# A change to a kernel

A Trainium2 kernel in Tile for eight cores. Each change is traced through the code before it is run; then its result is given, and at the end why.

## The inputs

From the reference program:

~~~python
D_MODEL = 1024
BATCH = 1
SEQ = 2048
DEPTH = 1
HEAD_DIM = 64
HEADS_PER_GROUP = 8
DILATION_GROUPS = ((128, 1), (512, 4), (2048, 16))
N_GROUPS = len(DILATION_GROUPS)
ATTN_QKV_WIDTH = N_GROUPS * HEADS_PER_GROUP * HEAD_DIM
ATTN_OUT_WIDTH = HEADS_PER_GROUP * HEAD_DIM
BAND_BLOCK = 128
ROPE_THETA = 10000.0
LRU_WIDTH = 1024
LRU_BLOCKS = 16
LRU_BLOCK_WIDTH = LRU_WIDTH // LRU_BLOCKS
CONV_WIDTH = 4
LRU_C = 8.0
N_BRANCHES = 2
SPLIT_SIZES = (ATTN_QKV_WIDTH, ATTN_QKV_WIDTH, ATTN_QKV_WIDTH, ATTN_OUT_WIDTH,
               LRU_WIDTH, LRU_WIDTH, N_BRANCHES * D_MODEL)
IN_WIDTH = sum(SPLIT_SIZES)
SPLIT_POINTS = [int(v) for v in np.cumsum(SPLIT_SIZES)[:-1]]
DEEPNORM_ALPHA = (2.0 * DEPTH) ** 0.25
DEEPNORM_BETA = (8.0 * DEPTH) ** -0.25
LN_EPS = 1e-5
NEG_INF = -1e30
kernel_name = "hybrid_dilated_attn_rglru_deepnorm"
~~~

The reference program's inputs, by name, type and shape, before any split over the cores:

~~~text
x: bfloat16 [1, 2048, 1024]
w_in: bfloat16 [1, 1024, 9216]
b_in: bfloat16 [1, 9216]
conv_w: bfloat16 [1, 4, 1024]
conv_b: bfloat16 [1, 1024]
lru_wr: bfloat16 [1, 16, 64, 64]
lru_br: bfloat16 [1, 1024]
lru_wi: bfloat16 [1, 16, 64, 64]
lru_bi: bfloat16 [1, 1024]
lru_lambda: bfloat16 [1, 1024]
w_attn_proj: bfloat16 [1, 512, 1024]
w_lru_proj: bfloat16 [1, 1024, 1024]
w_out: bfloat16 [1, 1024, 1024]
b_out: bfloat16 [1, 1024]
ln_gain: bfloat16 [1, 1024]
ln_bias: bfloat16 [1, 1024]
~~~

## The kernel

This version passes the check below.

~~~python
import numpy as np
import ml_dtypes
from concourse import mybir
import concourse.bass as bass
from concourse.kernels.custom_comms.mesh import tile_mesh_allgather_device, tile_mesh_alltoall_device
from concourse.libnrt import PhysicalAddress, get_dma_mask_from_physical, logical_to_physical_core_id
GRP = [list(range(8))]
BF = mybir.dt.bfloat16
F32 = mybir.dt.float32
A = mybir.AluOpType
AF = mybir.ActivationFunctionType
AX = mybir.AxisListType
S = 2048
HS = 1024
NB = ml_dtypes.bfloat16
ALPHA = 2.0 ** 0.25
MESH = ("core_a", "core_b", "hbm")
def input_shard_spec():
    return {
        "lru_wr": (None, MESH, None, None),
        "lru_wi": (None, MESH, None, None),
        "conv_w": (None, None, MESH),
        "conv_b": (None, MESH),
        "lru_br": (None, MESH),
        "lru_bi": (None, MESH),
        "lru_lambda": (None, MESH),
    }
def _tables():
    j = np.arange(32, dtype=np.float64)
    inv = (10000.0 ** (-(j.astype(np.float32)) / np.float32(32))).astype(np.float32)
    ang = np.arange(S, dtype=np.float32)[None, :] * inv[:, None]
    cos = np.cos(ang.astype(np.float64))
    sin = np.sin(ang.astype(np.float64))
    p = np.arange(128)
    cosT = cos[p % 32]
    sinT = sin[p % 32] * np.where((p % 64) < 32, -1.0, 1.0)[:, None]
    NEG = -1e30
    q = np.arange(128)[:, None]
    k = np.arange(128)[None, :]
    prev = np.where(q <= k, 0.0, NEG)
    diag = np.where(q >= k, 0.0, NEG)
    qi = (np.arange(128) % 64)[:, None]
    m2a = np.where(qi >= np.arange(64)[None, :], 0.0, NEG)
    m2b = np.where(qi + 64 >= k, 0.0, NEG)
    mask = np.concatenate([prev, diag, m2a, m2b], axis=1)
    ident = np.eye(128)
    return cosT.astype(NB), sinT.astype(NB), mask.astype(NB), ident.astype(NB)
class Weave:
    def __init__(self):
        self.i = 0
        self.side = []
    def add(self, gen, n, start, end):
        self.side.append([gen, n, 0, start, end])
    def drain(self, gen):
        for s in self.side:
            if s[0] is gen:
                for _ in gen:
                    pass
                s[2] = s[1]
    def tick(self):
        for s in list(self.side):
            gen, n, done, a, b = s
            want = n * min(1.0, max(0.0, (self.i - a) / (b - a)))
            while s[2] < want:
                try:
                    if next(gen) == "wait":
                        break
                    s[2] += 1
                except StopIteration:
                    s[2] = n + 10 ** 6
    def finish(self):
        for s in self.side:
            for _ in s[0]:
                pass
def kernel(tc, ins, outs):
    nc = tc.nc
    out = outs[0]
    cosT, sinT, maskT, identT = _tables()
    cos_d = nc.inline_tensor(cosT, name="cos_tab")
    sin_d = nc.inline_tensor(sinT, name="sin_tab")
    mask_d = nc.inline_tensor(maskT, name="mask_tab")
    id_d = nc.inline_tensor(identT, name="id_tab")
    pid = nc.sync.partition_id()
    pida = nc.scalar.partition_id()
    w_in = ins["w_in"][0]
    b_in = ins["b_in"][0]
    x = ins["x"][0]
    from contextlib import ExitStack
    with ExitStack() as st:
        P = st.enter_context(tc.sbuf_pool(name="per", bufs=1))
        W2 = st.enter_context(tc.sbuf_pool(name="w2", bufs=2))
        W3 = st.enter_context(tc.sbuf_pool(name="w3", bufs=3))
        PS = st.enter_context(tc.psum_pool(name="ps", bufs=2))
        DR = st.enter_context(tc.tile_pool(name="dr", bufs=1, space=bass.MemoryType.DRAM))
        BIG = st.enter_context(tc.sbuf_pool(name="big", bufs=10))
        st.enter_context(tc.manual_schedule(engines={mybir.EngineType.SP, mybir.EngineType.Pool}))
        dma = nc.sync.dma_start
        adma = nc.scalar.dma_start
        gdma = nc.gpsimd.dma_start
        xown = P.tile([128, 2, 1024], BF, name="xown")
        ident = P.tile([128, 128], BF, name="ident")
        Wm = P.tile([128, 8, 896], BF, name="Wm")
        brow = P.tile([29, 128], BF, name="brow")
        bnat = P.tile([128, 256], BF, name="bnat")
        mask = P.tile([128, 448], BF, name="mask")
        bd = P.tile([128, 2, 128], BF, name="bd")
        xo = P.tile([128, 2, 8, 128], BF, name="xo")
        wqk = w_in[:, 0:3072].rearrange("(k p) (t g c) -> p t g k c", p=128, t=2, g=3)
        wvv = w_in[:, 3072:5120].rearrange("(k p) (g c) -> p g k c", p=128, g=4)
        wug = w_in[:, 5120:7168].rearrange("(k p) (g c) -> p g k c", p=128, g=2)
        bqk = b_in[0:3072].rearrange("(t g c) -> t g c", t=2, g=3)
        def wload(eng, dst, n, src, after=None):
            w = src.shape[3]
            for g in range(n):
                d = eng(out=Wm[:, :, dst + g * w:dst + (g + 1) * w], in_=src[:, g])
                if after is not None:
                    tc.add_manual_dep(d.ins, after.ins.name,
                                      mybir.DependencyInfo(mybir.DependencyClass.Sync, mybir.DependencyReason.DATA),
                                      reason="gather first")
        dma(out=ident[:], in_=id_d[:])
        dma(out=xown[:, 0, :], in_=x[bass.ds(pid * 128, 128), :])
        wload(dma, 0, 2, wqk[:, 0, 0:2, :, bass.ds(pid * 64, 64)])
        wload(dma, 128, 2, wqk[:, 1, 0:2, :, bass.ds(pid * 64, 64)])
        adma(out=brow[0:2, :].rearrange("t (g c) -> t g c", g=2), in_=bqk[:, 0:2, bass.ds(pida * 64, 64)])
        for t in range(2):
            adma(out=brow[2:3, t * 64:(t + 1) * 64], in_=bqk[t:t + 1, 2, bass.ds(pida * 64, 64)])
        adma(out=brow[3:5, :], in_=b_in[5120:7168].rearrange("(g c) -> g c", g=2)[:, bass.ds(pida * 128, 128)])
        adma(out=brow[13:29, :], in_=b_in[7168:9216].rearrange("(t p) -> t p", p=128))
        adma(out=brow[9:13, :], in_=ins["conv_w"][0])
        for c, nm in ((5, "conv_b"), (6, "lru_br"), (7, "lru_bi"), (8, "lru_lambda")):
            adma(out=brow[c:c + 1, :], in_=ins[nm][:, :])
        adma(out=bnat[:].rearrange("p (g c) -> p g c", g=4),
             in_=b_in[3072:5120].rearrange("(g c) -> g c", g=4)[:, bass.ds(pida * 64, 64)].partition_broadcast(128))
        nc.vector.memset(bd[:], 0.0)
        for i, nm in enumerate(("lru_wr", "lru_wi")):
            for b in range(2):
                adma(out=bd[b * 64:(b + 1) * 64, i, b * 64:(b + 1) * 64], in_=ins[nm][0, b])
        hstate = P.tile([128, 1], F32, name="hstate")
        nc.vector.memset(hstate[:], 0.0)
        VN = P.tile([128, 16, 4, 65], BF, name="VN")
        nc.gpsimd.memset(VN[:, :, :, 64:65], 1.0)
        uraw = P.tile([128, 3 + S], BF, name="uraw")
        nc.gpsimd.memset(uraw[:, 0:3], 0.0)
        X = [[BIG.tile([128, 8, 4, 128], BF, name="big") for kh in range(2)] for h in range(2)]
        def own_transposed(h):
            pt = PS.tile([128, 1024], BF, name="tr")
            for k in range(8):
                nc.tensor.transpose(pt[:, k * 128:(k + 1) * 128], xown[:, h, k * 128:(k + 1) * 128], ident[:])
            nc.vector.tensor_copy(xo[:, h, 0:4, :].rearrange("p k t -> p (k t)"), pt[:, 0:512])
            last = nc.vector.tensor_copy(xo[:, h, 4:8, :].rearrange("p k t -> p (k t)"), pt[:, 512:1024])
            with tc.collective(replica_groups=GRP, shared_outs=[X[h][0][:], X[h][1][:]], sems=2, stream=f"x{h}") as cc:
                for kh in range(2):
                    inc = cc.remote_dma_broadcast_einops(
                        X[h][kh][:].rearrange("p r k t -> p r (k t)"),
                        xo[:, h, kh * 4:kh * 4 + 4, :].rearrange("p k t -> p (k t)"),
                        remote_sem=cc.sems[kh], repeat="R p f -> S p R f")
                for kh in range(2):
                    cc.wait_inc(cc.sems[kh], inc, acquire=[X[h][kh][:]])
            return last
        evac0 = own_transposed(0)
        cosb, sinb = [], []
        def load_tab(eng, h):
            cos = W2.tile([128, HS], BF, name="cos", bufs=1)
            sin = W2.tile([128, HS], BF, name="sin", bufs=1)
            eng(out=cos[:], in_=cos_d[:, h * HS:(h + 1) * HS])
            eng(out=sin[:], in_=sin_d[:, h * HS:(h + 1) * HS])
            cosb.append(cos)
            sinb.append(sin)
        wload(dma, 640, 1, wvv[:, 0:1, :, bass.ds(pid * 64, 64)], after=evac0)
        wload(dma, 704, 3, wvv[:, 1:4, :, bass.ds(pid * 64, 64)])
        load_tab(dma, 0)
        def load_mid():
            wload(dma, 384, 2, wug[:, :, :, bass.ds(pid * 128, 128)])
        def load_late():
            dma(out=xown[:, 1, :], in_=x[bass.ds(pid * 128 + HS, 128), :])
            dma(out=mask[:], in_=mask_d[:])
            wload(dma, 256, 2, wqk[:, :, 2, :, bass.ds(pid * 64, 64)])
        ptb = PS.tile([128, 1024], BF, name="tr")
        nc.tensor.transpose(ptb[:, 0:29], brow[:], ident[0:29, 0:29])
        bcol = P.tile([128, 29], F32, name="bcol")
        nc.vector.tensor_copy(bcol[:], ptb[:, 0:29])
        hb = P.tile([128, 29], F32, name="hb")
        nc.vector.tensor_scalar(out=hb[:], in0=bcol[:], scalar1=0.5, scalar2=None, op0=A.mult)
        sp = P.tile([128, 6], F32, name="sp")
        nc.scalar.activation(sp[:, 0:1], bcol[:, 8:9], AF.Abs)
        nc.scalar.activation(sp[:, 1:2], sp[:, 0:1], AF.Exp, scale=-1.0)
        nc.scalar.activation(sp[:, 2:3], sp[:, 1:2], AF.Ln, bias=1.0)
        nc.vector.tensor_scalar(out=sp[:, 3:4], in0=bcol[:, 8:9], scalar1=-1.0, scalar2=0.0, op0=A.mult, op1=A.max)
        nc.vector.tensor_tensor(out=sp[:, 3:4], in0=sp[:, 3:4], in1=sp[:, 2:3], op=A.add)
        nc.vector.tensor_scalar(out=sp[:, 4:5], in0=sp[:, 3:4], scalar1=4.0, scalar2=None, op0=A.mult)
        nc.vector.tensor_scalar(out=sp[:, 5:6], in0=sp[:, 3:4], scalar1=-4.0, scalar2=None, op0=A.mult)
        QT = P.tile([128, S], BF, name="QT")
        KT = P.tile([128, S], BF, name="KT")
        Q2 = P.tile([64, S], BF, name="Q2")
        K2 = P.tile([64, S], BF, name="K2")
        V1 = P.tile([128, 4, 4, 65], BF, name="V1")
        V2 = P.tile([128, 16, 65], BF, name="V2")
        scrV = DR.tile([2, S, 65], BF, name="scrV")
        gatD = [DR.tile([7, 128, 1024], BF, name=f"gat{h}") for h in range(2)]
        scrO1 = DR.tile([S, 34], F32, name="scrO1")
        scrO2 = DR.tile([S, 34], F32, name="scrO2")
        wg = [BIG.tile([128, 8, 512], BF, name="big") for c in range(4)]
        WV = Weave()
        bulk = []
        later = []
        ready = set()
        def tick():
            WV.i += 1
            if bulk and WV.i >= 7:
                o, i_ = bulk.pop(0)
                dma(out=o, in_=i_)
            for f in list(later):
                if f[0] <= WV.i:
                    later.remove(f)
                    f[1]()
            WV.tick()
        SG, GA = {}, {}
        def mm_T(ps, h, ti, c, ks):
            for k in ks:
                nc.tensor.matmul(ps[:].rearrange("p (r t) -> p r t", r=4), Wm[:, k, ti * 128:(ti + 1) * 128],
                                 X[h][k // 4][:, c * 4:c * 4 + 4, k % 4, :], start=(k == 0), stop=(k == 7))
        def new_mm():
            return PS.tile([128, 512], F32, name="mm", bufs=3)
        def rope_start(h, ti, raw):
            rot = W2.tile([128, HS], BF, name="rot")
            for b in range(2):
                dma(out=rot[b * 64:b * 64 + 32, :], in_=raw[b * 64 + 32:b * 64 + 64, :])
                dma(out=rot[b * 64 + 32:b * 64 + 64, :], in_=raw[b * 64:b * 64 + 32, :])
            def fin():
                t0 = h * HS
                cos, sin = cosb[h], sinb[h]
                t1 = W2.tile([128, HS], BF, name="t1", bufs=1)
                nc.vector.tensor_tensor(out=t1[:], in0=raw[:], in1=cos[:], op=A.mult)
                nc.vector.tensor_tensor(out=rot[:], in0=rot[:], in1=sin[:], op=A.mult)
                if ti < 2:
                    d = (QT, KT)[ti]
                    nc.vector.tensor_tensor(out=d[:, t0:t0 + HS], in0=t1[:], in1=rot[:], op=A.add)
                else:
                    nc.vector.tensor_tensor(out=Q2[:, t0:t0 + HS], in0=t1[0:64], in1=rot[0:64], op=A.add)
                    nc.vector.tensor_tensor(out=K2[:, t0:t0 + HS], in0=t1[64:128], in1=rot[64:128], op=A.add)
                if ti > 0:
                    ready.add(("qk" if ti == 1 else "q2", h))
            later.append((WV.i + 2, fin))
        def evac_raw(raw, ti, c, ps):
            nc.scalar.activation(raw[:, c * 512:(c + 1) * 512], ps[:], AF.Identity, bias=bcol[:, ti:ti + 1])
        def new_raw():
            return W2.tile([128, HS], BF, name="raw", bufs=2)
        def proj_qk(h, ti):
            raw = new_raw()
            for c in range(2):
                ps = new_mm()
                mm_T(ps, h, ti, c, range(8))
                evac_raw(raw, ti, c, ps)
                if c == 1:
                    rope_start(h, ti, raw)
                tick()
        def proj_first():
            raws = [new_raw(), new_raw()]
            pss = {}
            todo = [(0, 0), (0, 1), (1, 0)]
            for t in todo:
                pss[t] = new_mm()
                mm_T(pss[t], 0, t[0], t[1], range(4))
            for t in todo:
                mm_T(pss[t], 0, t[0], t[1], range(4, 8))
                evac_raw(raws[t[0]], t[0], t[1], pss[t])
                if t == (0, 1):
                    rope_start(0, 0, raws[0])
                    load_mid()
                tick()
            ps = new_mm()
            mm_T(ps, 0, 1, 1, range(8))
            evac_raw(raws[1], 1, 1, ps)
            rope_start(0, 1, raws[1])
            load_late()
            tick()
        def proj_u(h):
            t0 = h * HS
            for c in range(2):
                ps = new_mm()
                mm_T(ps, h, 3, c, range(8))
                nc.scalar.activation(uraw[:, 3 + t0 + c * 512:3 + t0 + (c + 1) * 512], ps[:], AF.Identity,
                                     bias=bcol[:, 3:4])
                tick()
        def proj_g(h):
            sg = W2.tile([128, HS], BF, name="sg")
            tg = W2.tile([128, HS], BF, name="tg", bufs=1)
            SG[h] = sg
            for c in range(2):
                sl = slice(c * 512, (c + 1) * 512)
                ps = new_mm()
                mm_T(ps, h, 4, c, range(8))
                nc.scalar.activation(sg[:, sl], ps[:], AF.Identity, bias=bcol[:, 4:5])
                nc.scalar.activation(tg[:, sl], ps[:], AF.Tanh, bias=hb[:, 4:5], scale=0.5)
                if c == 1:
                    def fin():
                        nc.vector.tensor_scalar(out=tg[:], in0=tg[:], scalar1=0.5, scalar2=0.5, op0=A.mult, op1=A.add)
                        nc.vector.tensor_tensor(out=sg[:], in0=sg[:], in1=tg[:], op=A.mult)
                        ready.add(("g", h))
                    later.append((WV.i + 2, fin))
                tick()
        def proj_v(h):
            t0 = h * HS
            bn = bnat[:].rearrange("p (g d) -> p g d", g=4)
            for t in range(8):
                ps = new_mm()
                for k in range(8):
                    nc.tensor.matmul(ps[:, 0:256], X[h][k // 4][:, t, k % 4, :], Wm[:, k, 640:896],
                                     start=(k == 0), stop=(k == 7))
                nc.vector.tensor_tensor(out=VN[:, h * 8 + t, :, 0:64], in0=ps[:, 0:256].rearrange("p (g d) -> p g d", g=4),
                                        in1=bn, op=A.add)
                if t % 2 == 1:
                    if t == 7:
                        for g in (1, 2):
                            gdma(out=scrV[g - 1, t0:t0 + HS, :].rearrange("(t p) f -> p t f", p=128),
                                 in_=VN[:, h * 8:h * 8 + 8, g, :])
                        for n in range(2 * h, 2 * h + 2):
                            gdma(out=V1[:, n, :, :], in_=scrV[0, n * 512:(n + 1) * 512, :].rearrange("(m r) f -> m r f", r=4))
                        gdma(out=V2[h * 64:(h + 1) * 64, :, :], in_=scrV[1, t0:t0 + HS, :].rearrange("(i r) f -> i r f", r=16))
                        ga = W2.tile([128, 8, 64], BF, name="ga")
                        GA[h] = ga
                        graw = VN[:, h * 8:h * 8 + 8, 3, 0:64]
                        nc.scalar.activation(ga[:], graw, AF.Tanh, scale=0.5)
                        def fin():
                            nc.vector.tensor_scalar(out=ga[:], in0=ga[:], scalar1=0.5, scalar2=0.5, op0=A.mult, op1=A.add)
                            nc.vector.tensor_tensor(out=ga[:], in0=ga[:], in1=graw, op=A.mult)
                            ready.add(("v", h))
                        later.append((WV.i + 2, fin))
                    tick()
        RL, RA = {}, {}
        def lru(h):
            while ("g", h) not in ready:
                yield "wait"
            snd = W2.tile([128, 8, 128], BF, name="sndl", bufs=1)
            sg = SG[h]
            ch = []
            a2s = W2.tile([128, 2, 512], F32, name="f1024", bufs=1)
            for c in range(2):
                t0 = h * HS + c * 512
                acc = W2.tile([128, 512], F32, name="a_", bufs=2)
                uc = W2.tile([128, 512], BF, name="uc")
                nc.vector.tensor_scalar(out=acc[:], in0=uraw[:, t0:t0 + 512], scalar1=bcol[:, 9:10], scalar2=bcol[:, 5:6],
                                        op0=A.mult, op1=A.add)
                for j in range(1, 4):
                    o = acc if j < 3 else uc
                    nc.vector.scalar_tensor_tensor(out=o[:], in0=uraw[:, t0 + j:t0 + j + 512], scalar=bcol[:, 9 + j:10 + j],
                                                   op0=A.mult, in1=acc[:], op1=A.add)
                yield
                tr = W2.tile([128, 512], F32, name="tr_", bufs=1)
                ti = W2.tile([128, 512], BF, name="ti_")
                for i, d in ((0, tr), (1, ti)):
                    ps = new_mm()
                    nc.tensor.matmul(ps[:], bd[:, i, :], uc[:], start=True, stop=True)
                    nc.scalar.activation(d[:], ps[:], AF.Tanh, bias=hb[:, 6 + i:7 + i], scale=0.5)
                a = acc
                a2 = a2s[:, c]
                nc.scalar.activation(a[:], tr[:], AF.Exp, bias=sp[:, 5:6], scale=sp[:, 5:6])
                nc.scalar.activation(tr[:], tr[:], AF.Tanh, bias=sp[:, 4:5], scale=sp[:, 4:5])
                nc.scalar.activation(a2, a[:], AF.Square)
                yield
                nc.vector.scalar_tensor_tensor(out=ti[:], in0=ti[:], scalar=1.0, op0=A.add, in1=uc[:], op1=A.mult)
                nc.vector.scalar_tensor_tensor(out=a2, in0=a2, scalar=1.0, op0=A.add, in1=tr[:], op1=A.mult)
                ch.append((a, a2, ti))
            yield
            mus = []
            for c in range(2):
                a, a2, ti = ch[c]
                mu = W2.tile([128, 512], BF, name="uc")
                nc.scalar.activation(mu[:], a2, AF.Sqrt, scale=0.25)
                mus.append(mu)
            yield
            for c in range(2):
                a, a2, ti = ch[c]
                nc.vector.tensor_tensor(out=ti[:], in0=mus[c][:], in1=ti[:], op=A.mult)
                hh = W2.tile([128, 512], BF, name="hh", bufs=1)
                nc.vector.tensor_tensor_scan(out=hh[:], data0=a[:], data1=ti[:], initial=hstate[:, 0:1], op0=A.mult, op1=A.add)
                nc.vector.tensor_copy(hstate[:], hh[:, 511:512])
                nc.vector.tensor_tensor(out=snd[:, c * 4:(c + 1) * 4, :].rearrange("p a b -> p (a b)"), in0=hh[:],
                                        in1=sg[:, c * 512:(c + 1) * 512], op=A.mult)
                yield
            rcv = W2.tile([128, 8, 128], BF, name="rcvl")
            tile_mesh_alltoall_device(tc, rcv[:], snd[:], replica_groups=GRP, stream=f"l{h}")
            RL[h] = rcv
        def attention(h):
            t0 = h * HS
            OC = W2.tile([128, 3, 8, 34], F32, name="OC", bufs=1)
            O12 = W2.tile([128, 2, 8, 34], F32, name="O12", bufs=1)
            QTr = QT[:].rearrange("p (m r) -> p r m", r=4)
            KTr = KT[:].rearrange("p (m r) -> p r m", r=4)
            Q2r = Q2[:].rearrange("p (m r) -> p r m", r=16)
            K2r = K2[:].rearrange("p (m r) -> p r m", r=16)
            class Unit:
                def __init__(u, blocks, dst, post=None):
                    u.blocks, u.dst, u.post = blocks, dst, post
                    u.off = [sum(b[0] for b in blocks[:i]) for i in range(len(blocks) + 1)]
                def s1(u):
                    sps = PS.tile([128, 512], F32, name="S", bufs=2)
                    sm = W3.tile([128, 512], F32, name="Sm", bufs=2)
                    u.pb = W3.tile([128, 512], BF, name="Pb", bufs=2)
                    for i, b in enumerate(u.blocks):
                        b[2](sps[:, u.off[i]:u.off[i + 1]])
                    for i, b in enumerate(u.blocks):
                        sl = slice(u.off[i], u.off[i + 1])
                        nc.vector.tensor_tensor_reduce(out=sm[:, sl], in0=sps[:, sl], in1=b[1], op0=A.add, op1=A.min,
                                                       scale=-0.125, scalar=1e30, accum_out=u.dst[:, i, 32:33])
                    for i, b in enumerate(u.blocks):
                        sl = slice(u.off[i], u.off[i + 1])
                        nc.scalar.activation(u.pb[:, sl], sm[:, sl], AF.Exp, bias=u.dst[:, i, 32:33], scale=-1.0)
                def s2(u):
                    n = u.off[-1]
                    kw = min(128, u.blocks[0][0])
                    pt = PS.tile([128, 1024], BF, name="tr")
                    for c in range(n // kw):
                        nc.tensor.transpose(pt[0:kw, c * 128:(c + 1) * 128], u.pb[:, c * kw:(c + 1) * kw], ident[:])
                    u.pts = W3.tile([128, 512], BF, name="pts", bufs=2)
                    n = n // kw * 128
                    nc.vector.tensor_copy(u.pts[0:kw, 0:n], pt[0:kw, 0:n])
                def s3(u):
                    nb = len(u.blocks)
                    ops = PS.tile([128, 512], F32, name="O", bufs=1)
                    kw = min(128, u.blocks[0][0])
                    for i, b in enumerate(u.blocks):
                        b[3](ops[:, i * 65:(i + 1) * 65],
                             [u.pts[0:kw, c * 128:(c + 1) * 128] for c in range(u.off[i] // kw, u.off[i + 1] // kw)])
                    o3 = ops[:, 0:nb * 65].rearrange("p (b f) -> p b f", f=65)
                    nc.scalar.copy(u.dst[:, :, 0:32].bitcast(BF), o3[:, :, 0:64])
                    nc.scalar.copy(u.dst[:, :, 33:34], o3[:, :, 64:65])
                    if u.post:
                        u.post()
            def blk01(g, n, r):
                k0 = 0 if n == 0 else n - 1
                def score(o):
                    if g == 0:
                        nc.tensor.matmul(o, QT[0:64, n * 128:(n + 1) * 128], KT[0:64, k0 * 128:(n + 1) * 128], start=True, stop=True)
                    else:
                        nc.tensor.matmul(o, QTr[64:128, r, n * 128:(n + 1) * 128], KTr[64:128, r, k0 * 128:(n + 1) * 128],
                                         start=True, stop=True)
                def pv(o, pts):
                    ks = [n] if n == 0 else [n - 1, n]
                    for i, kb in enumerate(ks):
                        v = VN[:, kb, 0, :] if g == 0 else V1[:, kb, r, :]
                        nc.tensor.matmul(o, pts[i], v, start=(i == 0), stop=(i == len(ks) - 1))
                return (128, mask[:, 128:256], score, pv) if n == 0 else (256, mask[:, 0:256], score, pv)
            def blk2(r8):
                w = 64 * (h + 1)
                def score(o):
                    for rr in range(2):
                        r = rr * 8 + r8
                        nc.tensor.matmul(o[rr * 64:(rr + 1) * 64], Q2r[:, r, h * 64:(h + 1) * 64], K2r[:, r, 0:w],
                                         start=True, stop=True)
                def pv(o, pts):
                    for rr in range(2):
                        r = rr * 8 + r8
                        nc.tensor.matmul(o[rr * 64:(rr + 1) * 64], pts[0][:, rr * 64:(rr + 1) * 64], V2[0:w, r, :],
                                         start=True, stop=True)
                return (w, mask[:, 256:320] if h == 0 else mask[:, 320:448], score, pv)
            units = []
            u0 = [Unit([blk01(0, 8 * h + 2 * j + e, 0) for e in range(2)], OC[:, 0, 2 * j:2 * j + 2, :]) for j in range(4)]
            def post1(n):
                gdma(out=scrO1[n * 512:(n + 1) * 512, :].rearrange("(m r) f -> m r f", r=4),
                     in_=O12[:, 0, (n - 2 * h) * 4:(n - 2 * h) * 4 + 4, :])
                if n % 2 == 1:
                    gdma(out=OC[:, 1, :, :], in_=scrO1[t0:t0 + HS, :].rearrange("(t p) f -> p t f", p=128))
            for n in (2 * h, 2 * h + 1):
                if n == 0:
                    units.append(Unit([blk01(1, 0, r) for r in range(4)], O12[:, 0, 0:4, :], lambda: post1(0)))
                else:
                    for rp in range(2):
                        j = (n - 2 * h) * 4 + rp * 2
                        units.append(Unit([blk01(1, n, rp * 2 + e) for e in range(2)], O12[:, 0, j:j + 2, :],
                                          (lambda n=n: post1(n)) if rp == 1 else None))
            def post2():
                d2 = scrO2[t0:t0 + HS, :].rearrange("(i rr r) f -> i rr r f", rr=2, r=8)
                for rr in range(2):
                    gdma(out=d2[:, rr, :, :], in_=O12[rr * 64:(rr + 1) * 64, 1, :, :])
                gdma(out=OC[:, 2, :, :], in_=scrO2[t0:t0 + HS, :].rearrange("(t p) f -> p t f", p=128))
            for q in range(2):
                units.append(Unit([blk2(q * 4 + b) for b in range(4)], O12[:, 1, q * 4:(q + 1) * 4, :],
                                  post2 if q == 1 else None))
            need = [("v", h)] * (len(units) - 2) + [("q2", h)] * 2
            need0 = [("qk", h)] * 4
            units, need = (u0 + units, need0 + need) if h == 0 else (units + u0, need + need0)
            N = len(units)
            for i in range(N + 2):
                while i < N and need[i] not in ready:
                    yield "wait"
                if i < N:
                    units[i].s1()
                if 1 <= i <= N:
                    units[i - 1].s2()
                if i >= 2:
                    units[i - 2].s3()
                yield
            yield
            yield
            nm, ll = OC[:, :, :, 32], OC[:, :, :, 33]
            M = W2.tile([128, 8], F32, name="cM", bufs=1)
            nc.vector.tensor_tensor(out=M[:], in0=nm[:, 0], in1=nm[:, 1], op=A.min)
            nc.vector.tensor_tensor(out=M[:], in0=M[:], in1=nm[:, 2], op=A.min)
            E = W2.tile([128, 3, 8], F32, name="cE", bufs=1)
            nc.vector.tensor_tensor(out=E[:], in0=M[:].unsqueeze(1).to_broadcast([128, 3, 8]), in1=nm, op=A.subtract)
            nc.scalar.activation(E[:], E[:], AF.Exp)
            yield
            L = W2.tile([128, 3, 8], F32, name="cL", bufs=1)
            nc.vector.tensor_tensor(out=L[:], in0=E[:], in1=ll, op=A.mult)
            nc.vector.tensor_tensor(out=M[:], in0=L[:, 0, :], in1=L[:, 1, :], op=A.add)
            nc.vector.tensor_tensor(out=M[:], in0=M[:], in1=L[:, 2, :], op=A.add)
            nc.vector.reciprocal(M[:], M[:])
            nc.vector.tensor_tensor(out=E[:], in0=E[:], in1=M[:].unsqueeze(1).to_broadcast([128, 3, 8]), op=A.mult)
            Y = W2.tile([128, 3, 8, 64], BF, name="cY", bufs=1)
            for g in range(3):
                nc.vector.tensor_tensor(out=Y[:, g], in0=OC[:, g, :, 0:32].bitcast(BF),
                                        in1=E[:, g, :].unsqueeze(2).to_broadcast([128, 8, 64]), op=A.mult)
            yield
            nc.vector.tensor_tensor(out=Y[:, 0], in0=Y[:, 0], in1=Y[:, 1], op=A.add)
            nc.vector.tensor_tensor(out=Y[:, 0], in0=Y[:, 0], in1=Y[:, 2], op=A.add)
            snd = W2.tile([128, 8, 64], BF, name="snda", bufs=1)
            nc.vector.tensor_tensor(out=snd[:], in0=Y[:, 0], in1=GA[h][:], op=A.mult)
            rcv = W2.tile([128, 8, 64], BF, name="rcva")
            tile_mesh_alltoall_device(tc, rcv[:], snd[:], replica_groups=GRP, stream=f"a{h}")
            RA[h] = rcv
            yield
        def gates():
            for dt in range(16):
                ps = new_mm()
                for k in range(8):
                    nc.tensor.matmul(ps[:, 0:256].rearrange("p (h t) -> p h t", h=2),
                                     wg[dt // 4][:, k, (dt % 4) * 128:(dt % 4 + 1) * 128], xo[:, :, k, :],
                                     start=(k == 0), stop=(k == 7))
                nc.scalar.activation(G[:, dt, :], ps[:, 0:256], AF.Tanh, bias=hb[:, 13 + dt:14 + dt], scale=0.5)
                if dt % 2 == 1:
                    tick()
        def gather_rows(yb, h):
            gat = gatD[h]
            with tc.collective(replica_groups=GRP, shared_outs=[gat[:]], sems=1, stream=f"rows{h}") as tcc:
                for arm in tc.SwitchCoreId([mybir.EngineType.Pool]):
                    lg = arm.logical % 128
                    rank = lg % 8
                    node = arm.logical // 128
                    root = logical_to_physical_core_id(lg - rank, node, trn_type="TRN2")
                    if rank == 0:
                        total = 0
                        for r in range(1, 8):
                            src = logical_to_physical_core_id(lg + r, node, trn_type="TRN2")
                            total += bin(get_dma_mask_from_physical(src, root)).count("1")
                        tcc.wait_entry_barrier(synchronizes=[gat[:]])
                        tcc.wait_inc(tcc.sems[0], total, acquire=[gat[:]])
                    else:
                        pa = PhysicalAddress.from_phys(root, node_id=node)
                        tcc.remote_dma(gat[rank - 1], yb[:], remote_sem=tcc.sems[0], pid=pa.pnc, routing_id=pa.rid,
                                       dma_engine_mask=get_dma_mask_from_physical(arm.pa.phys, root))
            with tc.If(pid == 0):
                dma(out=out[0, h * HS:h * HS + 128, :], in_=yb[:])
                dma(out=out[0, h * HS + 128:(h + 1) * HS, :].rearrange("(r p) f -> r p f", r=7), in_=gat[:])
        def phase2(h):
            rl = RL[h]
            xb = W2.tile([128, 1024], F32, name="f1024", bufs=1)
            nc.vector.scalar_tensor_tensor(out=xb[:], in0=xown[:, h, :], scalar=ALPHA, op0=A.mult, in1=bob[:], op1=A.add)
            mg = W2.tile([128, 8, 128], BF, name="raw", bufs=2)
            m1s = []
            for q in range(2):
                pl = new_mm()
                for j in range(4):
                    for k in range(8):
                        nc.tensor.matmul(pl[:, j * 128:(j + 1) * 128], wl[q][:, k, j * 128:(j + 1) * 128], rl[:, k, :],
                                         start=(k == 0), stop=(k == 7))
                m1 = W2.tile([128, 4, 128], BF, name="m1", bufs=2)
                nc.vector.scalar_tensor_tensor(out=m1[:], in0=G[:, 8 + q * 4:12 + q * 4, h * 128:(h + 1) * 128], scalar=1.0,
                                               op0=A.add, in1=pl[:].rearrange("p (a b) -> p a b", a=4), op1=A.mult)
                m1s.append(m1)
                tick()
            raf = RA[h][:].rearrange("p a b -> p (a b)")
            pt = PS.tile([128, 1024], BF, name="tr")
            for k in range(4):
                nc.tensor.transpose(pt[:, k * 128:(k + 1) * 128], raf[:, k * 128:(k + 1) * 128], ident[:])
            aT = W2.tile([128, 4, 128], BF, name="aT", bufs=1)
            nc.vector.tensor_copy(aT[:], pt[:, 0:512].rearrange("p (a b) -> p a b", a=4))
            for q in range(2):
                pa = new_mm()
                for j in range(4):
                    dt = q * 4 + j
                    for k in range(4):
                        nc.tensor.matmul(pa[:, j * 128:(j + 1) * 128], wa[:, k, dt * 128:(dt + 1) * 128], aT[:, k, :],
                                         start=(k == 0), stop=(k == 3))
                m2 = W2.tile([128, 4, 128], BF, name="m2", bufs=1)
                nc.vector.scalar_tensor_tensor(out=m2[:], in0=G[:, q * 4:q * 4 + 4, h * 128:(h + 1) * 128], scalar=1.0,
                                               op0=A.add, in1=pa[:].rearrange("p (a b) -> p a b", a=4), op1=A.mult)
                nc.vector.tensor_tensor(out=mg[:, q * 4:q * 4 + 4, :], in0=m1s[q][:], in1=m2[:], op=A.add)
            tick()
            z = xb
            stt = W2.tile([128, 2, 6], F32, name="stt", bufs=1)
            for c in range(2):
                sl = slice(c * 512, (c + 1) * 512)
                po = new_mm()
                for k in range(8):
                    nc.tensor.matmul(po[:], mg[:, k, :], wo[c][:, k, :], start=(k == 0), stop=(k == 7))
                nc.vector.scalar_tensor_tensor(out=z[:, sl], in0=po[:], scalar=0.5, op0=A.mult, in1=xb[:, sl], op1=A.add)
                nc.vector.bn_stats(stt[:, c, :], z[:, sl])
                tick()
            mv = W2.tile([128, 4], F32, name="mv", bufs=1)
            nc.vector.bn_aggr(mv[:, 0:2], stt[:])
            nc.vector.tensor_scalar(out=mv[:, 2:3], in0=mv[:, 1:2], scalar1=1e-5, scalar2=None, op0=A.add)
            nc.scalar.activation(mv[:, 2:3], mv[:, 2:3], AF.Sqrt)
            nc.vector.reciprocal(mv[:, 3:4], mv[:, 2:3])
            yb = W2.tile([128, 1024], BF, name="t1", bufs=1)
            nc.vector.tensor_scalar(out=yb[:], in0=z[:], scalar1=mv[:, 0:1], scalar2=mv[:, 3:4], op0=A.subtract, op1=A.mult)
            nc.vector.tensor_tensor(out=yb[:], in0=yb[:], in1=lng[:], op=A.mult)
            nc.vector.tensor_tensor(out=yb[:], in0=yb[:], in1=lnb[:], op=A.add)
            gather_rows(yb, h)
        att0, att1, lr0, lr1 = attention(0), attention(1), lru(0), lru(1)
        WV.add(att0, 18, 7, 22)
        WV.add(lr0, 9, 11, 21)
        proj_first()
        proj_v(0)
        own_transposed(1)
        def load_w(t, nm, q):
            if nm == "w_attn_proj":
                src = ins[nm][0].rearrange("(k p) c -> p k c", p=128)
            elif nm == "w_in":
                src = w_in[:, 7168 + q * 512:7168 + (q + 1) * 512].rearrange("(k p) c -> p k c", p=128)
            else:
                src = ins[nm][0][:, q * 512:(q + 1) * 512].rearrange("(k p) c -> p k c", p=128)
            n = src.shape[1] // 2
            for i in range(2):
                bulk.append((t[:, i * n:(i + 1) * n, :], src[:, i * n:(i + 1) * n, :]))
        def big():
            return BIG.tile([128, 8, 512], BF, name="big")
        wa = BIG.tile([128, 4, 1024], BF, name="big")
        wl = [big()]
        wo = []
        for q in range(4):
            load_w(wg[q], "w_in", q)
        load_w(wa, "w_attn_proj", 0)
        load_w(wl[0], "w_lru_proj", 0)
        proj_u(0)
        proj_g(0)
        proj_qk(0, 2)
        wl.append(big())
        load_w(wl[1], "w_lru_proj", 1)
        wo.append(big())
        load_w(wo[0], "w_out", 0)
        WV.add(att1, 19, 21, 36)
        WV.add(lr1, 9, 25, 36)
        proj_qk(1, 0)
        load_tab(dma, 1)
        proj_qk(1, 1)
        proj_v(1)
        proj_qk(1, 2)
        proj_u(1)
        proj_g(1)
        wo.append(big())
        load_w(wo[1], "w_out", 1)
        G = BIG.tile([128, 16, 256], BF, name="big")
        gates()
        lng = W2.tile([128, HS], BF, name="cos", bufs=1)
        lnb = W2.tile([128, HS], BF, name="sin", bufs=1)
        bob = W2.tile([128, HS], BF, name="tg", bufs=1)
        dma(out=lng[:], in_=ins["ln_gain"][0].partition_broadcast(128))
        dma(out=lnb[:], in_=ins["ln_bias"][0].partition_broadcast(128))
        dma(out=bob[:], in_=ins["b_out"][0].partition_broadcast(128))
        phase2(0)
        WV.drain(lr1)
        WV.drain(att1)
        phase2(1)
        WV.finish()
~~~

## The check

Each version is built for the chip and then run in the instruction-level simulator with its race detector on. The run must end, and the outputs must be finite and agree with the reference within bounds. A version can fail by a data race, a semaphore race, a deadlock, NaN or inf, wrong values, a read of memory that it has not written, or a refusal by the build. The simulator fills memory that was never written with NaN and refuses most reads of bytes that still belong to an earlier tile. Tile gives a tile its slot at its first write; tiles of one tag take their slots in the order in which the code first writes them, while other ready work may be reordered; a deadlock over slots is found when the kernel is built.

## Change 1, to the kernel above

~~~diff
--- before.py
+++ after.py
@@ -196,7 +196,6 @@
         V1 = P.tile([128, 4, 4, 65], BF, name="V1")
         V2 = P.tile([128, 16, 65], BF, name="V2")
         scrV = DR.tile([2, S, 65], BF, name="scrV")
-        gatD = [DR.tile([7, 128, 1024], BF, name=f"gat{h}") for h in range(2)]
         scrO1 = DR.tile([S, 34], F32, name="scrO1")
         scrO2 = DR.tile([S, 34], F32, name="scrO2")
         wg = [BIG.tile([128, 8, 512], BF, name="big") for c in range(4)]
@@ -362,16 +361,12 @@
                 nc.vector.scalar_tensor_tensor(out=a2, in0=a2, scalar=1.0, op0=A.add, in1=tr[:], op1=A.mult)
                 ch.append((a, a2, ti))
             yield
-            mus = []
-            for c in range(2):
-                a, a2, ti = ch[c]
-                mu = W2.tile([128, 512], BF, name="uc")
-                nc.scalar.activation(mu[:], a2, AF.Sqrt, scale=0.25)
-                mus.append(mu)
+            mu = W2.tile([128, 2, 512], BF, name="mu", bufs=1)
+            nc.scalar.activation(mu[:], a2s[:], AF.Sqrt, scale=0.25)
             yield
             for c in range(2):
                 a, a2, ti = ch[c]
-                nc.vector.tensor_tensor(out=ti[:], in0=mus[c][:], in1=ti[:], op=A.mult)
+                nc.vector.tensor_tensor(out=ti[:], in0=mu[:, c], in1=ti[:], op=A.mult)
                 hh = W2.tile([128, 512], BF, name="hh", bufs=1)
                 nc.vector.tensor_tensor_scan(out=hh[:], data0=a[:], data1=ti[:], initial=hstate[:, 0:1], op0=A.mult, op1=A.add)
                 nc.vector.tensor_copy(hstate[:], hh[:, 511:512])
@@ -477,12 +472,12 @@
             for q in range(2):
                 units.append(Unit([blk2(q * 4 + b) for b in range(4)], O12[:, 1, q * 4:(q + 1) * 4, :],
                                   post2 if q == 1 else None))
-            need = [("v", h)] * (len(units) - 2) + [("q2", h)] * 2
-            need0 = [("qk", h)] * 4
+            need = [{("v", h), ("qk", h)}] * (len(units) - 2) + [{("q2", h), ("v", h)}] * 2
+            need0 = [{("qk", h), ("v", h)}] * 4
             units, need = (u0 + units, need0 + need) if h == 0 else (units + u0, need + need0)
             N = len(units)
             for i in range(N + 2):
-                while i < N and need[i] not in ready:
+                while i < N and not need[i] <= ready:
                     yield "wait"
                 if i < N:
                     units[i].s1()
@@ -531,8 +526,9 @@
                 if dt % 2 == 1:
                     tick()
         def gather_rows(yb, h):
-            gat = gatD[h]
-            with tc.collective(replica_groups=GRP, shared_outs=[gat[:]], sems=1, stream=f"rows{h}") as tcc:
+            gat = gats[h]
+            sl = [g[:, i, :] for g in gat for i in range(4)]
+            with tc.collective(replica_groups=GRP, shared_outs=[gat[0][:], gat[1][:]], sems=1, stream=f"rows{h}") as tcc:
                 for arm in tc.SwitchCoreId([mybir.EngineType.Pool]):
                     lg = arm.logical % 128
                     rank = lg % 8
@@ -543,15 +539,17 @@
                         for r in range(1, 8):
                             src = logical_to_physical_core_id(lg + r, node, trn_type="TRN2")
                             total += bin(get_dma_mask_from_physical(src, root)).count("1")
-                        tcc.wait_entry_barrier(synchronizes=[gat[:]])
-                        tcc.wait_inc(tcc.sems[0], total, acquire=[gat[:]])
+                        tcc.wait_entry_barrier(synchronizes=[gat[0][:], gat[1][:]])
+                        tcc.wait_inc(tcc.sems[0], total, acquire=[gat[0][:], gat[1][:]])
                     else:
                         pa = PhysicalAddress.from_phys(root, node_id=node)
-                        tcc.remote_dma(gat[rank - 1], yb[:], remote_sem=tcc.sems[0], pid=pa.pnc, routing_id=pa.rid,
+                        tcc.remote_dma(sl[rank], yb[:], remote_sem=tcc.sems[0], pid=pa.pnc, routing_id=pa.rid,
                                        dma_engine_mask=get_dma_mask_from_physical(arm.pa.phys, root))
+            o = out[0, h * HS:(h + 1) * HS, :].rearrange("(r p) f -> p r f", p=128)
             with tc.If(pid == 0):
-                dma(out=out[0, h * HS:h * HS + 128, :], in_=yb[:])
-                dma(out=out[0, h * HS + 128:(h + 1) * HS, :].rearrange("(r p) f -> r p f", r=7), in_=gat[:])
+                dma(out=o[:, 0, :], in_=yb[:])
+                dma(out=o[:, 1:4, :], in_=gat[0][:, 1:4, :])
+                dma(out=o[:, 4:8, :], in_=gat[1][:])
         def phase2(h):
             rl = RL[h]
             xb = W2.tile([128, 1024], F32, name="f1024", bufs=1)
@@ -641,10 +639,10 @@
         load_w(wo[0], "w_out", 0)
         WV.add(att1, 19, 21, 36)
         WV.add(lr1, 9, 25, 36)
+        proj_v(1)
+        load_tab(dma, 1)
         proj_qk(1, 0)
-        load_tab(dma, 1)
         proj_qk(1, 1)
-        proj_v(1)
         proj_qk(1, 2)
         proj_u(1)
         proj_g(1)
@@ -658,6 +656,7 @@
         dma(out=lng[:], in_=ins["ln_gain"][0].partition_broadcast(128))
         dma(out=lnb[:], in_=ins["ln_bias"][0].partition_broadcast(128))
         dma(out=bob[:], in_=ins["b_out"][0].partition_broadcast(128))
+        gats = [[BIG.tile([128, 4, 1024], BF, name="big") for i in range(2)] for h in range(2)]
         phase2(0)
         WV.drain(lr1)
         WV.drain(att1)
~~~

### Trace

1. The diff, in order.
 - `gatD`, two DRAM tiles, is removed.
 - `lru`: two `uc` tiles become one `mu` [128,2,512] BF, bufs=1, filled by one Sqrt over `a2s[:]`.
 - `attention`: `need` entries become sets, tested with `<=`.
 - `gather_rows`: the destination becomes two SBUF tiles `gat[0]`, `gat[1]`, the slice is `sl[rank]`, and there are three output DMAs.
 - `proj_v(1)` and `load_tab(dma, 1)` move ahead of `proj_qk(1, 0)`.
 - `gats`: four tiles of tag `big` are made before `phase2(0)`.

2. `mu`. The source `a2s` is [128,2,512] F32, the output [128,2,512] BF in SBUF: legal on ScalarE. Both halves are written by `scalar_tensor_tensor(out=a2, ...)` before the yield that precedes the Sqrt. `mu[:, c]` is [128,512], the shape of `ti[:]`. Yields still number 4+1+1+2 = 8. Tag `uc` loses two tiles per call; its remaining tiles are last read by the `ti` product. With bufs=1, the `mu` of `lr1` needs the last read in `lr0`, which comes earlier in the code; step 4 counts that.

3. Space, bytes per partition.
 - Pool `per`: 4096+256+14336+256+512+896+512+4096+4+8320+4102+116+116+24+16384+4160, about 58.2 thousand.
 - `w2` before: about 60000 (cos, sin, rot, t1, raw, sg, tg, ga 22528; the lru tags and `f1024` 21504; the attention tags 11808; the phase2 tags about 4160). With `mu` it is 62048.
 - `w3`: 8192. `big`: 10×8192 = 81920.
 - The total is about 210410, and about 210530 with 32-byte padding. The usable limit is about 208 KiB = 212992, so some 2.4 KB remain. A hidden scratch of the collective helpers is not printed; the printed sum fits.

4. Ticks. `proj_first` ends at 4, `proj_v(0)` 8, `proj_u(0)` 10, `proj_g(0)` 12, `proj_qk(0,2)` 14. Now `proj_v(1)` ends at 18, the three `proj_qk(1,·)` at 20, 22, 24, u 26, g 28, gates 36.
 - `("g",0)` is ready at 13, so `lr0` finishes by 21. `("g",1)` is ready at 29. For `lr1` the want at 35 is 9·10/11 = 8.18, so the ninth `next` ends the generator at 35. `lr1` is thus complete before `phase2(0)`, and `xb` takes `f1024` after the last read of `a2s`.

5. Set conditions. Can an attention wait for ever, or read unset data?
 - `att0`: qk is ready at 5, v at 9 (`later` at 7+2), q2 at 15. Its first unit runs at 9. Unit 7 stalls from 13 to 15 and then goes on. It has 16 yields (N=9); the generator ends at 21.
 - `att1` begins at 22. v is ready at 19, qk at 23 (`rope_start(1,1)` at 21), q2 at 25. At 23 the want is 2.53, so three steps run; units 4 and 5 need q2, and at 25 `later` runs before `WV.tick()`. N=10 gives 17 yields, and the end comes at 35.
 - Both are finished before `phase2(0)`, so `RA[0]` and `RA[1]` exist. `OC` with bufs=1 is used by `att0`, then `att1`. With v now ready before qk, the old single test would have let `att1` read `QT` early; the set `{("v", h), ("qk", h)}` closes that.

6. The moved `proj_v(1)`. It writes VN tiles 8 to 15, `V1` blocks 2 and 3, `V2[64:128]` and `scrV` rows from 1024. `att0` reads VN 0 to 7, `V1` 0 and 1, `V2[0:64]` with w=64: disjoint. Its Pool DMAs wait for VN, directly or through the `scrV` stores, hence for X[1], whose collective was issued at tick 8, ahead on Pool. No earlier Pool entry depends on them. `ga` has two buffers.

7. `load_tab(dma, 1)` rewrites the sole `cos` and `sin` slots. Are the h=0 tables still wanted? `rope_start(0, 2)` is called with `WV.i` 13, so its `fin` runs at tick 15, inside `proj_v(1)`; `load_tab` follows at 18. The next reader is the `fin` of (1,0) at 21, which picks `cosb[1]`. Its SP wait is on DVE work whose `rot` DMAs stand earlier on SP.

8. `raw` and `rot`, two slots each, now see (1,0), (1,1), (1,2) consecutively. The `fin` of (1,0) runs at 21; (1,2) first writes after tick 22. The slot is free by then in code order.

9. Tag `big`, 10 slots: X 4, wg 4, wa and wl[0] make 10. Then wl[1], wo[0], wo[1] and G take the four X slots; X[0] is last read before tick 14, X[1] before 28. The four `gats` are tiles 15 to 18 and need the four wg slots. The last reader of wg is `gates()`, finished before `phase2`. No later read of wg exists, so no slot cycle arises. Each is 4×1024×2 = 8192 bytes, the slot size.

10. Gather. `sl[rank]` is [128,1024], as is `yb`. Ranks 1 to 3 fill `gat[0][:, 1:4]`, ranks 4 to 7 all of `gat[1]`. Index 0 is never written, and the output reads `gat[0][:, 1:4, :]`, so no NaN is read. `o` is [128,8,1024] with row r·128+p, which matches the tokens of rank r. Semaphore total and source masks are unchanged, and `wait_inc` acquires both tiles.

11. Reused SBUF against remote writes: can a peer write rank 0's old wg slot while rank 0 still runs `gates()`? DRAM `gatD` was never reused, so this ordering is newly needed. Both tiles are in `shared_outs` and in `wait_entry_barrier(synchronizes=...)` on rank 0. The X broadcasts also land in SBUF declared through `shared_outs`. How `remote_dma` on the senders waits for rank 0's entry lies inside the helper and is not printed; no printed line shows it missing. A sender also needs its own `gates()` and LN done.

12. Output DMAs are SP, SBUF to DRAM, under `tc.If(pid == 0)`, with equal shapes [128,3,1024] and [128,4,1024]. `yb` of h=1 reuses `t1` after the sends and the copy of h=0, as tracked accesses.

13. Weighing: no certain fault is met. The riskiest access is the remote write into recycled `big` slots, closed as far as printed by `shared_outs=[gat[0][:], gat[1][:]]` with the entry barrier; next is the 2.4 KB of spare SBUF. The forecast is that the version will pass.

Verdict before the run: it passes the check (chance of passing: 81 in 100).

### Result

The version passed the check.

## Why change 1 passed

A near version read memory that it had not written, or went out of bounds:

~~~text
concourse.bass_interp.WorkerFailure: Worker process crashed during simulation: 1 (exit code 1), 2 (exit code 1), 3 (exit code 1), 4 (exit code 1), 5 (exit code 1), 6 (exit code 1), 7 (exit code 1), 8 (exit code 1)
Worker 1 raised RuntimeError: Attempt to read data for sbuf tensor KT_198 (id: 27) accessed memory that's partially uninitialized
(The other workers' errors are in this exception's `raised`, and on stderr.)
~~~

From that version to this one:

~~~diff
--- before.py
+++ after.py
@@ -473,10 +473,10 @@
                 units.append(Unit([blk2(q * 4 + b) for b in range(4)], O12[:, 1, q * 4:(q + 1) * 4, :],
                                   post2 if q == 1 else None))
-            need = [("v", h)] * (len(units) - 2) + [("q2", h)] * 2
-            need0 = [("qk", h)] * 4
+            need = [{("v", h), ("qk", h)}] * (len(units) - 2) + [{("q2", h), ("v", h)}] * 2
+            need0 = [{("qk", h), ("v", h)}] * 4
             units, need = (u0 + units, need0 + need) if h == 0 else (units + u0, need + need0)
             N = len(units)
             for i in range(N + 2):
-                while i < N and need[i] not in ready:
+                while i < N and not need[i] <= ready:
                     yield "wait"
                 if i < N:
~~~

The easiest place to break was the reordering. `proj_v(1)` now precedes `proj_qk(1, 0)`, and the `fin` that adds `("v", 1)` to `ready` runs at tick 19. The `fin` for K, queued by `later.append((WV.i + 2, fin))` when `WV.i` is 21, runs only at 23. `WV.add(att1, 19, 21, 36)` gives a want of 19/15 = 1.27 at tick 22, so `att1` tries its first unit then.

In the near version that unit asked only for `("v", h)`. Its score matmul takes `KTr[64:128, r, k0 * 128:(n + 1) * 128]` with n = 2 and k0 = 1, covering tokens 512 to 1535. Tokens from 1024 on were not yet written, which fits `KT_198` being "partially uninitialized".

`need = [{("v", h), ("qk", h)}]`, tested by `not need[i] <= ready`, makes the unit yield "wait" at 22 and run at 23, where `tick()` calls the K `fin` before `WV.tick()`. Tile tracks dependencies from the accesses already traced, so it orders a read after earlier-traced writes and cannot make it wait for one traced later. In the old order `proj_qk(1, 1)` came before `proj_v(1)`, so `("v", 1)` implied K.

The trace in hindsight. The forecast was right, and step 5 decided it by naming the set test.

Step 5 is false in "read `QT` early". The Q `fin` of (1,0) runs at tick 21, before `att1` starts at 22; the tensor read early is `KT`, as the message says, and its second half is written at 23.

Step 3 is false in "about 210410": 58186 + 62048 + 8192 + 81920 = 210346, so its padded figure of 210530 is also 64 or so too high. The sum still fits, and the build accepted it.

Step 11 left the senders' entry wait unprinted. The pass settles it for the checker; no chip run is shown. The output reads are held by `acquire=[gat[0][:], gat[1][:]]`, since the wait itself only declares a count.

To carry over. When projections are reordered beneath a generator gated by readiness flags, list every tensor each unit reads and check that its flags cover all of them, rather than relying on one flag implying another through the old order.
